# A change to a kernel

A Trainium2 kernel in Tile for eight cores. Each change is traced through the code before it is run; then its result is given, and at the end why.

## The inputs

From the reference program:

~~~python
D_MODEL = 1024
BATCH = 1
SEQ = 256
DEPTH = 1
D_MIX = D_MODEL
ATT_WIDTH = D_MIX // 2
RET_WIDTH = D_MIX - ATT_WIDTH
ATT_HEADS = 8
ATT_KV_HEADS = 2
ATT_HEAD_DIM = ATT_WIDTH // ATT_HEADS
IDX_HEADS = 4
IDX_DIM = 64
TOPK_MAX = 256
Q_BLOCK = 128
RET_HEADS = 4
RET_HEAD_DIM = RET_WIDTH // RET_HEADS
RET_CHUNK = 128
ROPE_BASE = 10000.0
N_BUCKETS = 32
MAX_DISTANCE = 128
N_EXPERTS = 32
TOP_K = 4
D_FF = D_MODEL
SWIGLU_ALPHA = 1.702
SWIGLU_LIMIT = 7.0
MOE_BLOCK = 256
LN_EPS = 1e-5
DN_ALPHA = (2 * DEPTH) ** 0.25
DN_BETA = (8 * DEPTH) ** -0.25
IN_SPLITS = (ATT_WIDTH, ATT_KV_HEADS * ATT_HEAD_DIM, ATT_KV_HEADS * ATT_HEAD_DIM,
             IDX_HEADS * IDX_DIM, IDX_DIM, IDX_HEADS,
             RET_WIDTH, RET_WIDTH, RET_WIDTH, RET_WIDTH)
D_IN = sum(IN_SPLITS)
kernel_name = "dsa_retention_hybrid_moe_deepnorm"
_drawn_inputs = setup_float32
def setup_float32(seed: int = 0) -> dict:
    key = jax.random.key(0)
    ks = jax.random.split(key, 20)
    f32 = jnp.float32
    D = D_MODEL
    nrm = lambda k, s: jax.random.normal(k, s, f32)
    col_scale = np.ones((D_IN,), np.float32)
    offs = np.concatenate([[0], np.cumsum(IN_SPLITS)])
    for j in (2, 8):
        col_scale[offs[j]:offs[j + 1]] = DN_BETA
    w_in = nrm(ks[3], (DEPTH, D, D_IN)) * D ** -0.5 * jnp.asarray(col_scale)
    return {
        "x": nrm(ks[0], (BATCH, SEQ, D)),
        "c": nrm(ks[1], (BATCH, D)),
        "rel_bias": nrm(ks[2], (N_BUCKETS, ATT_HEADS)) * 0.5,
        "w_ada": nrm(ks[4], (DEPTH, D, 6 * D)) * D ** -0.5 * 0.2,
        "b_ada": nrm(ks[5], (DEPTH, 6 * D)) * 0.01,
        "w_in": w_in,
        "ret_norm_g": 1.0 + 0.05 * nrm(ks[6], (DEPTH, RET_WIDTH)),
        "w_out": nrm(ks[7], (DEPTH, D_MIX, D)) * D_MIX ** -0.5 * DN_BETA,
        "ln1_g": 1.0 + 0.05 * nrm(ks[8], (DEPTH, D)),
        "ln1_b": 0.01 * nrm(ks[9], (DEPTH, D)),
        "w_router": nrm(ks[10], (DEPTH, D, N_EXPERTS)) * D ** -0.5,
        "b_router": 0.01 * nrm(ks[11], (DEPTH, N_EXPERTS)),
        "w_gate_up": nrm(ks[12], (DEPTH, N_EXPERTS, D, 2 * D_FF)) * D ** -0.5 * DN_BETA,
        "b_gate_up": 0.01 * nrm(ks[13], (DEPTH, N_EXPERTS, 2 * D_FF)),
        "w_down": nrm(ks[14], (DEPTH, N_EXPERTS, D_FF, D)) * D_FF ** -0.5 * DN_BETA,
        "b_down": 0.01 * nrm(ks[15], (DEPTH, N_EXPERTS, D)),
        "ln2_g": 1.0 + 0.05 * nrm(ks[16], (DEPTH, D)),
        "ln2_b": 0.01 * nrm(ks[17], (DEPTH, D)),
    }
def setup_float32(seed=0):
    import zlib
    import numpy as np
    out = dict(_drawn_inputs(seed))
    spreads = {}
    factors = {'b_ada': 4.021,
     'ret_norm_g': 4.169,
     'ln1_b': 4.172,
     'b_router': 7.644,
     'b_gate_up': 25.749,
     'b_down': 8.0,
     'ln2_b': 5.761,
     'rel_bias': 2.757}
    for name, (base, spread) in spreads.items():
        noise = np.random.default_rng([zlib.crc32(name.encode()), seed]).standard_normal(out[name].shape)
        drawn = base * np.exp(spread * noise) if base else spread * noise
        out[name] = __import__('jax').numpy.asarray(drawn.astype(out[name].dtype))
    for name, factor in factors.items():
        out[name] = (out[name] * factor).astype(out[name].dtype)
    return out
def setup_inputs():
    return {k: jnp.asarray(v).astype(jnp.bfloat16) for k, v in setup_float32(0).items()}
~~~

## The kernel

This version passes the check below. Parts that the changes do not touch are left out, as marked.

~~~python
import math
from contextlib import ExitStack
import ml_dtypes
import numpy as np
import concourse.tile as tile
from concourse import bass, mybir
F32 = mybir.dt.float32
BF = mybir.dt.bfloat16
I32 = mybir.dt.int32
ACT = mybir.ActivationFunctionType
ALU = mybir.AluOpType
AXX = mybir.AxisListType.X
AX = ("core_a", "core_b", "hbm")
G8 = [list(range(8))]
NEG = -1.0e30
TAKEN = -3.0e38
ALPHA = 2.0 ** 0.25
EPS = 1e-5
EPS_A = EPS / (ALPHA * ALPHA)
KB = 1024
ET = mybir.EngineType
def input_shard_spec():
    return {
        "c": (None, AX),
        "w_ada": (None, AX, None),
        "w_out": (None, None, AX),
        "w_gate_up": (None, AX, None, None),
        "b_gate_up": (None, AX, None),
        "w_down": (None, AX, None, None),
        "b_down": (None, AX, None),
    }
def _bucket(n):
    n = np.maximum(n, 0)
    nf = np.maximum(n, 1).astype(np.float32)
    large = 16 + (np.log(nf / np.float32(16)) / np.float32(math.log(128 / 16)) * np.float32(16)).astype(np.int32)
    return np.where(n < 16, n, np.minimum(large, 31))
def _constants():
    bf = ml_dtypes.bfloat16
    inv = 1.0 / (10000.0 ** (np.arange(0, 128, 2, dtype=np.float32) / 128))
    ang = np.arange(256, dtype=np.float32)[None, :] * inv[:, None]
    cos, sin = np.cos(ang), np.sin(ang)
    p = np.arange(128)
    m4 = 0.25 * (p[:, None] % 32 == p[None, :] % 32)
    su = np.zeros((128, 2, 32), np.float32)
    for u in range(2):
        su[p, u, 16 * u + p % 16] = 1.0
    wide = np.concatenate([np.concatenate([cos, cos]), np.concatenate([-sin, sin])], 1)
    hot = np.zeros((32, 512), np.float32)
    k = np.arange(256)
    hot[_bucket(255 - k), k] = 1.0
    q_of = p // 32
    q4 = np.zeros((8, 128), np.float32)
    q4[:4] = q_of[None, :] == np.arange(4)[:, None]
    ind = np.zeros((8, 2, 128), np.float32)
    for e in range(4):
        ind[e, e // 2, (e % 2) * 64:(e % 2) * 64 + 64] = 1.0
    core, small = [], []
    for r in range(8):
        g = 1.0 - 2.0 ** (-5.0 - (r // 2))
        ti = (r % 2) * 128 + np.arange(128)
        tj = np.arange(256)
        d = ti[None, :] - tj[:, None]
        dec = np.where(d >= 0, np.exp(np.maximum(d, 0) * math.log(g)), 0.0) * 128.0 ** -0.5
        dec = dec.reshape(2, 128, 128).transpose(1, 0, 2).reshape(128, 256)
        sel = np.zeros((128, 240), np.float32)
        sel[16 * r + np.arange(16), 112 + np.arange(16)] = 1.0
        core.append(np.concatenate([wide, dec, sel, m4, su.reshape(128, 64)], 1))
        sg = np.zeros((8, 128), np.float32)
        sg[r] = 1.0
        small.append(np.concatenate([q4, ind.reshape(8, 256), sg], 1))
    return hot.astype(bf), np.stack(core).astype(bf), np.stack(small).astype(bf)
class _Region:
    def __init__(self, pool, start, size):
        self.pool, self.at, self.end = pool, start, start + size
    def __call__(self, name, shape, dtype):
        n = int(np.prod(shape[1:])) * (4 if dtype == F32 else 2)
        t = self.pool.tile(list(shape), dtype, name=name, offset=self.at, tag=name)
        self.at += (n + 31) // 32 * 32
        assert self.at <= self.end, (name, self.at - self.end)
        return t
def kernel(tc, ins, outs):
    nc = tc.nc
    pid = nc.partition_id()
    hot_c, core_c, small_c = _constants()
    hot_d = nc.inline_tensor(hot_c, name="hot_c")
    core_d = nc.inline_tensor(core_c, name="core_c")
    small_d = nc.inline_tensor(small_c, name="small_c")
    V, S, P, PE, SP = nc.vector, nc.scalar, nc.gpsimd, nc.tensor, nc.sync
    mm = PE.matmul
    with tc.sbuf_pool(name="sb", bufs=1) as pool, tc.psum_pool(name="ps", bufs=1) as pp, tc.tile_pool(name="dr", bufs=1, space=bass.MemoryType.DRAM) as dp:
        def at(name, shape, dtype, off):
            return pool.tile(list(shape), dtype, name=name, offset=off, tag=name)
        early = _Region(pool, 96 * KB, 32 * KB)
        mid = _Region(pool, 128 * KB, 16 * KB)
        late = _Region(pool, 144 * KB, 32 * KB)
        perm = _Region(pool, 176 * KB, 212800 - 188 * KB)
        WORK = 212800 - 12 * KB
        work = _Region(pool, WORK, 12 * KB)
        def bank(tag, shape, dtype=F32, bufs=None):
            n = {"A": 2, "B": 4, "C": 2}[tag]
            return pp.tile(list(shape), dtype, name="ps" + tag, tag=tag, bufs=n)
        order = ExitStack()
        order.enter_context(tc.manual_schedule(engines={ET.PE, ET.DVE, ET.Activation, ET.Pool, ET.SP}))
        stream = []
        def ld(out, in_, size):
            d = SP.dma_start(out=out, in_=in_)
            if len(stream) < 4:
                stream.append((d, 0))
                return
            total = size
            for o, n in reversed(stream):
                total += n
                if total > 4 * 256 * KB:
                    tc.add_manual_dep(
                        d.ins, o.ins.name,
                        mybir.DependencyInfo(mybir.DependencyClass.Sync, mybir.DependencyReason.DATA), reason="pace")
                    break
            stream.append((d, size))
# ... lines 119 to 123 left out
        hot = late("hot", [32, 512], BF)
# ... lines 125 to 128 left out
        S.dma_start(out=relb[:], in_=ins["rel_bias"][:, :])
        S.dma_start(out=hot[:], in_=hot_d[:, :])
        S.dma_start(out=vrow[16:64, :], in_=ins["b_ada"].rearrange("o (k p) -> (o k) p", p=128))
        S.dma_start(out=vrow[0:8, :], in_=ins["ln1_g"].rearrange("o (k p) -> (o k) p", p=128))
        S.dma_start(out=vrow[8:16, :], in_=ins["ln1_b"].rearrange("o (k p) -> (o k) p", p=128))
        S.dma_start(out=vrow[64:128, :], in_=ins["b_gate_up"].rearrange("o e (k p) -> (o e k) p", p=128))
        wi = early("wi", [128, 8, 324], BF)
        win = ins["w_in"][0]
        def load_cols(dst, lo, n):
            src = win[:, lo:lo + n] if isinstance(lo, int) else win[:, bass.ds(lo, n)]
            m = 4 if n > 64 else 8
            for i in range(0, 8, m):
                ld(dst[:, i:i + m, :], src[i * 128:(i + m) * 128, :].rearrange("(k p) c -> p k c", p=128), 256 * KB)
        for i in range(2):
            ld(wi[:, 4 * i:4 * i + 4, :], win[i * 512:(i + 1) * 512, 768:1092].rearrange("(k p) c -> p k c", p=128), 324 * KB)
        wqk = early("wqk", [128, 8, 128], BF)
        wtm = early("wtm", [128, 8, 196], BF)
        wqr = early("wqr", [128, 8, 128], BF)
        wkr = early("wkr", [128, 8, 128], BF)
        wgr = mid("wgr", [128, 8, 128], BF)
        kv = pid // 4
        hd = pid // 2
        half = pid % 2
        load_cols(wqk[:, :, 0:64], pid * 64, 64)
        load_cols(wqk[:, :, 64:128], kv * 64 + 512, 64)
        load_cols(wtm[:, :, 0:64], kv * 64 + 640, 64)
        load_cols(wkr[:], hd * 128 + 1604, 128)
        load_cols(wqr[:], hd * 128 + 1092, 128)
        load_cols(wtm[:, :, 68:196], hd * 128 + 2116, 128)
        load_cols(wgr[:], hd * 128 + 2628, 128)
        epack = early("epack", [128, 768], BF)
        wide, dec = epack[:, 0:512], epack[:, 512:768]
        ld(epack[:], core_d[bass.ds(pid, 1), :, 0:768].rearrange("o p f -> (o p) f"), 192 * KB)
        for i in range(2, 6):
            ld(wada[:, i * 1024:(i + 1) * 1024], ins["w_ada"][0, :, i * 1024:(i + 1) * 1024], 256 * KB)
        xs = late("xs", [128, 2, 128], BF)
        woA = late("woA", [64, 8, 128], BF)
# ... lines 166 to 168 left out
        ppack = perm("ppack", [128, 432], BF)
        core, m4, su = ppack[:, 0:240], ppack[:, 240:368], ppack[:, 368:432]
        small = perm("small", [8, 512], BF)
        gn_col = perm("gn_col", [128, 1], BF)
        ln2r = perm("ln2r", [4, 4, 256], BF)
        bdn = perm("bdn", [4, 1024], BF)
        ld(woA[:], ins["w_out"][0, 0:512, :].rearrange("(r p) c -> p r c", p=64), 256 * KB)
        ld(woR[:], ins["w_out"][0, 512:1024, :].rearrange("(r p) c -> p r c", p=128), 256 * KB)
        ld(wrt[:], ins["w_router"][0].rearrange("(k p) e -> p k e", p=128), 128 * KB)
        ld(ppack[:], core_d[bass.ds(pid, 1), :, 768:1200].rearrange("o p f -> (o p) f"), 112 * KB)
        ld(small[:], small_d[bass.ds(pid, 1), :, :].rearrange("o p f -> (o p) f"), 8 * KB)
        gu_off, dn_off = (0, 48, 96, 144), (32, 80, 128, 32)
        gu, dn = [None] * 4, [None] * 4
        def load_gu(e):
            gu[e] = at("gu%d" % e, [128, 8, 2048], BF, gu_off[e] * KB)
            src = ins["w_gate_up"][0, e].rearrange("(k p) f -> p k f", p=128)
            for i in range(8):
                for j in range(2):
                    ld(gu[e][:, i, j * 1024:(j + 1) * 1024], src[:, i, j * 1024:(j + 1) * 1024], 256 * KB)
        def load_dn(ea, eb):
            for e in (ea, eb):
                dn[e] = at("dn%d" % e, [128, 8, 1024], BF, dn_off[e] * KB)
# ... lines 191 to 207 left out
        P.affine_select(out=ident[:], in_=ident[:], pattern=[[1, 128]], compare_op=ALU.is_equal, fill=0.0, base=0, channel_multiplier=-1)
        eps_t = perm("eps_t", [128, 3], F32)
# ... lines 210 to 216 left out
        P.affine_select(out=causal[:, 128:256], in_=causal[:, 128:256], pattern=[[-1, 128]], compare_op=ALU.is_ge, fill=NEG, base=0, channel_multiplier=1)
        identf = late("identf", [128, 128], F32)
        P.memset(identf[:], 1.0)
        P.affine_select(out=identf[:], in_=identf[:], pattern=[[1, 128]], compare_op=ALU.is_equal, fill=0.0, base=0, channel_multiplier=-1)
        upper = late("upper", [128, 128], BF)
        P.memset(upper[:], 1.0)
        P.affine_select(out=upper[:], in_=upper[:], pattern=[[1, 128]], compare_op=ALU.is_gt, fill=0.0, base=0, channel_multiplier=-1)
        ones = late("ones", [128, 128], BF)
        P.memset(ones[:], 1.0)
        iota = perm("iota", [128, 64], F32)
        P.iota(iota[:], pattern=[[1, 64]], base=0, channel_multiplier=0, allow_small_or_imprecise_dtypes=True)
        rw = late("rw", [128, 2, 40], F32)
        P.memset(rw[:], -2.0e30)
        def rsqrt(out, var, which):
            S.activation(out=out, in_=var, func=ACT.Ln, bias=eps_t[:, which:which + 1], scale=1.0)
            S.activation(out=out, in_=out, func=ACT.Exp, scale=-0.5)
        gotM = work("gotM", [128, 8, 16], F32)
        gotF = work("gotF", [128, 8, 32], F32)
        agR = work("agR", [128, 8, 128], BF)
        agA = work("agA", [64, 8, 256], BF)
        rFw = work("rF", [128, 8, 140], F32)
        rF, rS = rFw[:, :, 0:128].bitcast(BF), rFw[:, :, 128:140]
        talk = ExitStack()
        cc = talk.enter_context(tc.collective(replica_groups=G8, shared_outs=[gotM[:], gotF[:], agR[:], agA[:], rFw[:]], sems=5))
        sems = list(cc.sems)
        def gather(dst, src, i):
            return cc.remote_dma_broadcast_einops(dst[:], src, remote_sem=sems[i], repeat="R p f -> S p R f")
        sil = perm("sil", [128, 4], F32)
        sc2 = perm("sc2", [128, 2], BF)
        S.activation(out=sil[:, 0:1], in_=c_col[:], func=ACT.Exp, scale=-1.0)
        V.tensor_scalar(out=sil[:, 0:1], in0=sil[:, 0:1], scalar1=1.0, scalar2=None, op0=ALU.add)
        V.reciprocal(out=sil[:, 1:2], in_=sil[:, 0:1])
        V.tensor_tensor(out=sil[:, 2:3], in0=sil[:, 1:2], in1=c_col[:], op=ALU.mult)
        V.tensor_copy(out=sc2[:, 0:1], in_=sil[:, 2:3])
        V.tensor_tensor(out=sc2[:, 1:2], in0=sil[:, 2:3], in1=sc2[:, 0:1], op=ALU.subtract)
        mods = perm("mods", [128, 48], F32)
        def mod_partial(lo, n, nm):
            ps = bank("C", [128, n, 2])
            for j in range(n):
                mm(ps[:, j, :], lhsT=wada[:, (lo + j) * 128:(lo + j + 1) * 128], rhs=sc2[:], start=True, stop=True)
            return ps, late("pay" + nm, [128, n], F32)
        ps, payM = mod_partial(0, 16, "a")
        V.tensor_reduce(out=payM[:], in_=ps[:], axis=AXX, op=ALU.add)
        inc = gather(gotM, payM[:], 0)
        cc.wait_inc(sems[0], inc, acquire=[gotM[:]])
        xT = []
        for b in range(2):
# ... lines 264 to 268 left out
        V.tensor_copy(out=xs[:], in_=x_sb[:, :, bass.ds(pid * 128, 128)])
# ... lines 270 to 272 left out
        V.tensor_copy(out=vt[:], in_=vps[:])
        g1c, b1c, bada, bgu = vt[:, 0:8], vt[:, 8:16], vt[:, 16:64], vt[:, 64:128]
        rb = late("rb", [32, 128], BF)
        V.tensor_copy(out=rb[:], in_=relb[:, bass.ds(pid, 1)].to_broadcast([32, 128]))
        ps = bank("C", [128, 512])
        mm(ps[:], lhsT=rb[:], rhs=hot[:], start=True, stop=True)
        S.copy(out=tab[:, 0:256], in_=ps[:, 0:256])
        skew = dp.tile([129 * 512], BF, name="skew")
        P.dma_start(out=skew[0:65536].rearrange("(p f) -> p f", f=512), in_=tab[:])
        P.tensor_copy(out=wtm[:, :, 64:68], in_=wi[:, :, 320:324])
        bias = []
# ... lines 284 to 289 left out
        P.dma_start(out=gn_col[:], in_=ins["ret_norm_g"][:, bass.ds(hd * 128, 128)].rearrange("o p -> p o"))
        P.dma_start(out=brt[:], in_=ins["b_router"][:, :])
        for j, nm in enumerate(("ln1_g", "ln1_b", "ln2_g", "ln2_b")):
            P.dma_start(out=ln2r[:, j, :], in_=ins[nm].rearrange("o (q c) -> (o q) c", q=4))
        P.dma_start(out=bdn[:], in_=ins["b_down"][0])
        pick = early("pick", [8, 8, 128], F32)
        P.memset(pick[:], 1.0)
        P.affine_select(out=pick[:], in_=pick[:], pattern=[[1, 8], [0, 128]], compare_op=ALU.is_equal, fill=0.0, base=0, channel_multiplier=-1)
        V.tensor_reduce(out=mods[:, 0:16], in_=gotM[:].rearrange("p r j -> p j r"), axis=AXX, op=ALU.add)
        V.tensor_tensor(out=mods[:, 0:16], in0=mods[:, 0:16], in1=bada[:, 0:16], op=ALU.add)
        sca = perm("sca", [128, 8], F32)
        V.tensor_scalar(out=sca[:], in0=mods[:, 8:16], scalar1=1.0, scalar2=None, op0=ALU.add)
        hT = mid("hT", [128, 8, 256], BF)
        for k in (0, 4, 1, 5, 2, 6, 3, 7):
# ... lines 304 to 306 left out
            else:
                S.activation(out=hT[:, k, :], in_=src, func=ACT.Identity, scale=sca[:, k:k + 1], bias=mods[:, k:k + 1])
        def proj_t(parts, tag="B"):
            ps = bank(tag, [128, 256])
            for i, k in enumerate((0, 4, 1, 5, 2, 6, 3, 7)):
                for lo, w in parts:
                    n = w.shape[2]
                    mm(ps[lo:lo + n, :], lhsT=w[:, k, :], rhs=hT[:, k, :], start=(i == 0), stop=(i == 7), skip_group_check=True)
            return ps
        kiT = late("kiT", [128, 256], BF)
        ps = proj_t([(0, wi[:, :, 256:320]), (64, wi[:, :, 256:320])])
        S.copy(out=kiT[:], in_=ps[:])
# ... lines 319 to 352 left out
        m8 = [late("m8_%d" % u, [128, 8], F32) for u in range(2)]
        def select(times):
            for _ in range(times):
                for u in (1, 0):
                    V.max(out=m8[u][:], in_=acc[u][:])
                for u in (1, 0):
                    V.match_replace(out=acc[u][:], in_to_replace=m8[u][:], in_values=acc[u][:], imm_value=TAKEN)
        qT = late("qT", [64, 256], BF)
        kT = late("kT", [64, 256], BF)
        ps = proj_t([(0, wqk[:, :, 0:64]), (64, wqk[:, :, 64:128])])
        S.copy(out=qT[:], in_=ps[0:64, :])
        S.copy(out=kT[:], in_=ps[64:128, :])
        krT = late("krT", [128, 256], BF)
        qrT = late("qrT", [128, 128], BF)
        tmp = [late("rt%d" % i, [128, 256], F32) for i in range(2)]
        own = bass.ds(half * 128, 128)
        lg = [late("lg%d" % u, [128, 128 * (u + 1)], F32) for u in range(2)]
        select(3)
        for w, dst, cut, n in ((wkr, krT, slice(0, 256), 256), (wqr, qrT, own, 128)):
            pa = proj_t([(0, w[:])])
            pb = proj_t([(0, w[:, :, 64:128]), (64, w[:, :, 0:64])])
            S.copy(out=tmp[0][:, 0:n], in_=pa[:, cut])
            S.copy(out=tmp[1][:, 0:n], in_=pb[:, cut])
            P.tensor_tensor(out=tmp[0][:, 0:n], in0=tmp[0][:, 0:n], in1=wide[:, 0:256][:, cut], op=ALU.mult)
            P.tensor_tensor(out=tmp[1][:, 0:n], in0=tmp[1][:, 0:n], in1=wide[:, 256:512][:, cut], op=ALU.mult)
            P.tensor_tensor(out=dst[:], in0=tmp[0][:, 0:n], in1=tmp[1][:, 0:n], op=ALU.add)
            if n == 256:
                for u in (1, 0):
                    m = 128 * (u + 1)
                    ps = bank("C", [128, m])
                    mm(ps[:], lhsT=qT[:, u * 128:(u + 1) * 128], rhs=kT[:, 0:m], start=True, stop=True)
                    S.activation(out=lg[u][:], in_=ps[:], func=ACT.Identity, scale=0.125)
        for u in (1, 0):
            P.tensor_tensor(out=lg[u][:], in0=lg[u][:], in1=bias[u][:], op=ALU.add)
        psF, payF = mod_partial(16, 32, "f")
        select(3)
        V.tensor_reduce(out=payF[:], in_=psF[:], axis=AXX, op=ALU.add)
        incF = gather(gotF, payF[:], 1)
        vr = late("vr", [128, 2, 128], BF)
        for u in range(2):
            ps = bank("A", [128, 128])
            for k in range(8):
                mm(ps[:], lhsT=hT[:, k, u * 128:(u + 1) * 128], rhs=wtm[:, k, 68:196], start=(k == 0), stop=(k == 7))
            S.copy(out=vr[:, u, :], in_=ps[:])
        pg = proj_t([(0, wgr[:])])
        sg = late("sg", [128, 2, 128], F32)
        S.activation(out=sg[:, 0, :], in_=pg[:, own], func=ACT.Exp, scale=-1.0)
        S.activation(out=sg[:, 1, :], in_=sg[:, 0, :], func=ACT.Ln, bias=eps_t[:, 2:3], scale=1.0)
        S.activation(out=sg[:, 1, :], in_=sg[:, 1, :], func=ACT.Exp, scale=-1.0)
        sT = bank("B", [128, 2, 128])
        for j in range(2):
            mm(sT[:, j, :], lhsT=krT[:, j * 128:(j + 1) * 128], rhs=qrT[:], start=True, stop=True)
        select(2)
        sm = [late("sm%d" % u, [128, 4], F32) for u in range(2)]
        pbs = [late("pb%d" % u, [128, 128 * (u + 1)], BF) for u in range(2)]
        for u in (1, 0):
            V.tensor_scalar(out=acc[u][:], in0=acc[u][:], scalar1=-2.0e38, scalar2=NEG, op0=ALU.is_gt, op1=ALU.mult)
            V.tensor_tensor(out=lg[u][:], in0=lg[u][:], in1=acc[u][:], op=ALU.add)
            V.tensor_reduce(out=sm[u][:, 0:1], in_=lg[u][:], axis=AXX, op=ALU.max, negate=True)
            S.activation(out=lg[u][:], in_=lg[u][:], func=ACT.Exp, bias=sm[u][:, 0:1], scale=1.0, accum_out=sm[u][:, 1:2])
        att = late("att", [128, 2, 128], BF)
        V.tensor_tensor(out=att[:], in0=sT[:], in1=dec.rearrange("p (j i) -> p j i", j=2), op=ALU.mult)
        po = bank("B", [128, 128])
        for j in range(2):
            mm(po[:], lhsT=att[:, j, :], rhs=vr[:, j, :], start=(j == 0), stop=(j == 1))
        for u in (1, 0):
            V.reciprocal(out=sm[u][:, 2:3], in_=sm[u][:, 1:2])
            V.tensor_scalar(out=pbs[u][:], in0=lg[u][:], scalar1=sm[u][:, 2:3], scalar2=None, op0=ALU.mult)
        st = late("rst", [128, 6], F32)
        mv = late("rmv", [128, 4], F32)
        V.bn_stats(out=st[:], in_=po[:])
        V.bn_aggr(out=mv[:, 0:2], in_=st[:])
        payA = late("payA", [64, 256], BF)
        pTs = []
        for u in (1, 0):
# ... lines 428 to 430 left out
            pT = late("pT%d" % u, [128, u + 1, 128], BF)
            S.copy(out=pT[:], in_=pt_ps[:])
            pTs.append(pT)
            if u:
                rsqrt(mv[:, 2:3], mv[:, 1:2], 0)
        nrm = late("nrm", [128, 128], BF)
        V.tensor_scalar(out=nrm[:], in0=po[:], scalar1=mv[:, 0:1], scalar2=mv[:, 2:3], op0=ALU.subtract, op1=ALU.mult)
        V.scalar_tensor_tensor(out=sg[:, 0, :], in0=sg[:, 1, :], scalar=gn_col[:], in1=pg[:, own], op0=ALU.mult, op1=ALU.mult)
        pa = bank("C", [64, 256])
        for u in (1, 0):
            for j in range(u + 1):
                mm(pa[:, u * 128:(u + 1) * 128], lhsT=vtm[:, j, :], rhs=pTs[1 - u][:, j, :], start=(j == 0), stop=(j == u))
        S.copy(out=payA[:], in_=pa[:])
        pr = bank("B", [128, 128], BF)
        PE.transpose(pr[:], nrm[:], ident[:])
        payR = late("payR", [128, 128], BF)
        V.tensor_tensor(out=payR[:], in0=pr[:], in1=sg[:, 0, :], op=ALU.mult)
        def keep_warm(n, ps=None, busy=None):
            ps = ps or bank("B", [128, 8, 64])
            for _ in range(n):
                mm(ps[:].rearrange("p a b -> p (a b)"), lhsT=ident[:], rhs=z[:, 0, 0:512] if busy is None else busy, start=True, stop=True)
        old = x_sb[:, 0, 0:512]
        incA = gather(agA, payA[:], 2)
        incR = gather(agR, payR[:], 3)
        cc.wait_inc(sems[1], incF, acquire=[gotF[:]])
        cc.wait_inc(sems[2], incA, acquire=[agA[:]])
        cc.wait_inc(sems[3], incR, acquire=[agR[:]])
        V.tensor_reduce(out=mods[:, 16:48], in_=gotF[:].rearrange("p r j -> p j r"), axis=AXX, op=ALU.add)
        V.tensor_tensor(out=mods[:, 16:48], in0=mods[:, 16:48], in1=bada[:, 16:48], op=ALU.add)
# ... lines 460 to 464 left out
        ps = bank("C", [8, 2, 128])
        for i in range(2):
            PE.transpose(ps[:, i, :], gates[:, i * 8:i * 8 + 8], identf[:])
        V.tensor_copy(out=grows[:], in_=ps[:])
        keep_warm(3, None, old)
        smallf = late("smallf", [8, 128], F32)
        V.tensor_copy(out=smallf[:], in_=small[:, 384:512])
        garow = late("garow", [128, 128], F32)
        ps = bank("C", [128, 128])
        mm(ps[:], lhsT=smallf[:], rhs=grows[:, 0, :], start=True, stop=True)
        V.tensor_copy(out=garow[:], in_=ps[:])
# ... lines 476 to 478 left out
        V.tensor_scalar(out=acol[:], in0=mods[:, 32:40], scalar1=1.0, scalar2=None, op0=ALU.add)
        V.tensor_tensor(out=bcol[:], in0=acol[:], in1=b1c, op=ALU.mult)
        V.tensor_tensor(out=bcol[:], in0=bcol[:], in1=mods[:, 24:32], op=ALU.add)
        V.tensor_tensor(out=acol[:], in0=acol[:], in1=g1c, op=ALU.mult)
        ps = bank("B", [128, 2, 128])
        for u in range(2):
            for h in range(8):
                mm(ps[:, u, :], lhsT=agA[:, h, u * 128:(u + 1) * 128], rhs=woA[:, h, :], start=(h == 0), stop=False)
            for h in range(4):
                mm(ps[:, u, :], lhsT=agR[:, 2 * h + u, :], rhs=woR[:, h, :], start=False, stop=(h == 3))
        rpx = late("rpx", [128, 140], F32)
        rp = rpx[:, 0:128].bitcast(BF).rearrange("p (u f) -> p u f", u=2)
        rst = rpx[:, 128:140].rearrange("p (u s) -> p u s", u=2)
        rt = tmp[0][:].rearrange("p (u f) -> p u f", u=2)
        for u in range(2):
            V.tensor_tensor(out=rt[:, u, :], in0=ps[:, u, :], in1=garow[:], op=ALU.mult)
            V.tensor_tensor(out=rp[:, u, :], in0=rt[:, u, :], in1=xs[:, u, :], op=ALU.add)
            V.bn_stats(out=rst[:, u, :], in_=rp[:, u, :])
        inc = gather(rFw, rpx[:], 4)
        lnr = perm("lnr", [128, 2, 256], BF)
        ln1r = late("ln1r", [128, 2, 256], BF)
# ... lines 500 to 506 left out
        for n in range(2):
# ... lines 508 to 510 left out
            S.copy(out=gfb0[:, n * 512:(n + 1) * 512], in_=ps[:].rearrange("p k f -> p (k f)"))
        cc.wait_inc(sems[4], inc, acquire=[rFw[:]])
        talk.close()
        for e in range(4):
# ... lines 515 to 519 left out
        for u in range(2):
            mv = late("lmv%d" % u, [128, 4], F32)
            V.bn_aggr(out=mv[:, 0:2], in_=rS[:, :, 6 * u:6 * u + 6])
            rsqrt(mv[:, 2:3], mv[:, 1:2], 1)
            mvs.append(mv)
            if u == 1:
                V.tensor_scalar(out=mv[:, 3:4], in0=mv[:, 0:1], scalar1=mv[:, 2:3], scalar2=-1.0, op0=ALU.mult, op1=ALU.mult)
                S.activation(out=z[:, 1, 0:512].rearrange("p (r f) -> p r f", r=4), in_=rF[:, 0:4, 128:256], func=ACT.Identity, scale=mv[:, 2:3], bias=mv[:, 3:4])
        mv = mvs[0]
        V.tensor_scalar(out=z[:, 0, :].rearrange("p (r f) -> p r f", r=8), in0=rF[:, :, 0:128], scalar1=mv[:, 0:1], scalar2=mv[:, 2:3], op0=ALU.subtract, op1=ALU.mult)
        mv = mvs[1]
        V.tensor_scalar(out=z[:, 1, 512:1024].rearrange("p (r f) -> p r f", r=4), in0=rF[:, 4:8, 128:256], scalar1=mv[:, 0:1], scalar2=mv[:, 2:3], op0=ALU.subtract, op1=ALU.mult)
        keep_warm(6, None, agR[:, 0:4, :].rearrange("p r f -> p (r f)"))
# ... lines 533 to 541 left out
        sel = late2("sel", [128, 2, 32], BF)
# ... lines 543 to 551 left out
        V.tensor_copy(out=rw[:, :, 0:32], in_=lps[:])
# ... lines 553 to 559 left out
        V.tensor_scalar(out=rz[:, 0, :], in0=r8[:, :, 0], scalar1=-1.0, scalar2=None, op0=ALU.mult)
        for u in range(2):
            S.activation(out=rl[:, u, :], in_=rw[:, u, 0:32], func=ACT.Exp, bias=rz[:, 0, u:u + 1], scale=1.0)
        S.copy(out=x1[:], in_=px[:])
        P.tensor_tensor(out=x1[:], in0=x1[:], in1=ln1r[:, 0, :], op=ALU.mult)
        P.tensor_tensor(out=x1[:], in0=x1[:], in1=ln1r[:, 1, :], op=ALU.add)
# ... lines 566 to 568 left out
        V.tensor_scalar(out=sel[:], in0=rw[:, :, 0:32], scalar1=-2.0e38, scalar2=None, op0=ALU.is_lt)
# ... lines 570 to 576 left out
        V.tensor_scalar(out=place[:], in0=sel[:, :, mine], scalar1=-4096.0, scalar2=4096.0, op0=ALU.mult, op1=ALU.add)
        V.tensor_tensor(out=place[:], in0=place[:], in1=pos_ps[:, :, mine], op=ALU.add)
# ... lines 579 to 586 left out
        V.tensor_tensor(out=gate[:], in0=rl[:], in1=sel[:], op=ALU.mult)
        most = perm("most", [1, 1], I32)
        V.tensor_reduce(out=most[:], in_=cnt_ps[0:1, mine], axis=AXX, op=ALU.max)
        V.tensor_reduce(out=rz[:, 1, :], in_=gate[:], axis=AXX, op=ALU.add)
        V.reciprocal(out=rz[:, 2, :], in_=rz[:, 1, :])
        V.tensor_tensor(out=mg[:], in0=gate[:, :, mine], in1=rz[:, 2, :].unsqueeze(2).to_broadcast([128, 2, 4]), op=ALU.mult)
        for u in range(2):
            P.tensor_tensor(out=ohg[:, u], in0=oh[:, u], in1=mg[:, u, :].unsqueeze(2).to_broadcast([128, 4, 64]), op=ALU.mult)
        xg = perm("xg", [128, 8, 256], BF)
        def gather_tokens(pr, tag, engines):
            cols = slice(128 * pr, 128 * pr + 128)
            for b in range(2):
# ... lines 599 to 611 left out
        ps = bank("C", [128, 2, 2, 128], BF)
        for pr in range(2):
            for u in range(2):
                PE.transpose(ps[:, pr, u, :], ohg[:, u, 2 * pr:2 * pr + 2, :].rearrange("p e s -> p (e s)"), ident[:])
        V.tensor_copy(out=pt[:], in_=ps[:])
# ... lines 617 to 619 left out
        load_dn(2, 3)
        def hidden_mm(e):
            gp = bank("B", [128, 8, 64])
            up = bank("B", [128, 8, 64])
            for k in range(8):
                for t, lo in ((gp, 0), (up, 8)):
                    for f in range(8):
                        mm(t[:, f, :], lhsT=gu[e][:, k, (lo + f) * 128:(lo + f + 1) * 128], rhs=xg[:, k, e * 64:(e + 1) * 64], start=(k == 0 and f == 0), stop=(k == 7), skip_group_check=True)
            return gp, up
        def hidden_act(h, e, gp, up, ac=None):
            w = [pool.tile([128, 8, 64], BF, name="w%d" % i, tag="w%d" % i, offset=WORK + i * 2 * KB, bufs=2) for i in range(3)]
            ac = ac or pool.tile([128, 8, 64], BF, name="ac", tag="ac%d" % h, offset=WORK + (6 + h) * KB)
# ... lines 632 to 640 left out
            return ac
        def hidden(e, h, ac=None):
            return hidden_act(h, e, *hidden_mm(e), ac)
        def down_half(yp, pr, acts, lo, n, half):
            if half == 0 and pr == 0:
                mm(yp, lhsT=small[0:4, 128 + pr * 128:128 + (pr + 1) * 128], rhs=bdn[:, lo:lo + n], start=True, stop=False, skip_group_check=True)
            for k in range(4 * half, 4 * half + 4):
                for h in range(2):
                    mm(yp[h * 64:(h + 1) * 64, :], lhsT=acts[h][:, k, :], rhs=dn[2 * pr + h][:, k, lo:lo + n], start=False, stop=(k == 7), skip_group_check=True)
        def down(yp, pr, acts, lo, n):
            for half in range(2):
                down_half(yp, pr, acts, lo, n, half)
# ... lines 653 to 666 left out
        P.tensor_copy(out=gfb[:], in_=gfb0[:])
        m4f = tail("m4f", [128, 128], F32)
        P.tensor_copy(out=m4f[:], in_=m4)
# ... lines 670 to 681 left out
        yo = spill("yo", [64, 256], BF)
        def spill_pass(i):
            flat = [t[:].rearrange("p a b -> p (a b)") for t in spare]
            V.tensor_scalar(out=pk[:], in0=place[:], scalar1=-64.0 * i, scalar2=None, op0=ALU.add)
# ... lines 686 to 743 left out
        ypb = [bank("B", [128, 512]) for _ in range(2)]
        def down_bias(n):
            mm(ypb[n][:], lhsT=small[0:4, 256:384], rhs=bdn[:].rearrange("p (a n c) -> p n a c", a=2, n=2)[:, n], start=True, stop=False, skip_group_check=True)
        for n in range(2):
# ... lines 748 to 759 left out
        incs = {}
        def combine_and_send(q):
            lo = 256 * q
            part = slice(q // 2 * 256, q // 2 * 256 + 256)
            for u in range(2):
                mm(cps[q % 2][u][:, part], lhsT=pt[:, 1, u, :], rhs=y1[:, lo:lo + 256], start=False, stop=(q >= 2), skip_group_check=True)
            V.tensor_copy(out=ysb[:, q, 0, :], in_=cps[q % 2][0][:, part])
            S.copy(out=ysb[:, q, 1, :], in_=cps[q % 2][1][:, part])
            for j in ((), (), (2, 0, 1), (3,))[q]:
                incs[j] = cc.remote_dma_broadcast_einops(
                    ra[:, j].rearrange("p u c -> p (u c)"), ysb[:, j].rearrange("p u c -> p (u c)"),
                    remote_sem=sems[j], rearrange="R (S a) c -> S (R a) c")
            keep_warm((0, 2, 2, 0)[q], warm)
# ... lines 773 to 785 left out
        for q in range(4):
            if q == 3:
                keep_warm(2, warm)
            cc.wait_inc(sems[q], incs[q], acquire=[ra[:, q]])
            for u in range(2):
                mm(r2[32 * q:32 * q + 32, :], lhsT=su[:, 32 * u:32 * u + 32], rhs=ra[:, q, u, :], start=False, stop=(u == 1), skip_group_check=True)
# ... lines 792 to 811 left out
        for q in range(4):
            cc.wait_inc(sems[4 + q], incs[q], acquire=[fin[:, q]])
            (SP, S)[q % 2].dma_start(out=outs[0][0][:, q * 256:(q + 1) * 256].rearrange("(u p) c -> p u c", p=128), in_=fin[:, q])
        talk.close()
        order.close()
~~~

## The check

Each version is built for the chip and then run in the instruction-level simulator with its race detector on. The run must end, and the outputs must be finite and agree with the reference within bounds. A version can fail by a data race, a semaphore race, a deadlock, NaN or inf, wrong values, a read of memory that it has not written, or a refusal by the build. The simulator fills memory that was never written with NaN and refuses most reads of bytes that still belong to an earlier tile. Tile gives a tile its slot at its first write; tiles of one tag take their slots in the order in which the code first writes them, while other ready work may be reordered; a deadlock over slots is found when the kernel is built. The race detector takes semaphore waits and drains, with what follows from them, as order. Queue order serves between TensorE's matmuls and transposes, except in the row-tile case below; on another engine it does not order a compute instruction's write after an earlier compute instruction's read, whatever the distance. It also counts as data races, when nothing orders them, two engines on one PSUM bank and 32-partition quadrant, reads included; two matmuls from different row tiles of one tiling mode into one bank and quadrant; and two Pool instructions in which different Q7 cores both read or both write the same 16 partitions, the cores being counted from each operand's start partition. A wait on an engine's compute instruction covers its earlier compute instructions. Most reads of SBUF or PSUM bytes last written under another tensor's name are refused, padding included.

## Change 1, to the kernel above

~~~diff
--- before.py
+++ after.py
@@ -4,6 +4,7 @@
 import numpy as np
 import concourse.tile as tile
 from concourse import bass, mybir
+from concourse.replica_groups import get_hbm_peer
 F32 = mybir.dt.float32
 BF = mybir.dt.bfloat16
 I32 = mybir.dt.int32
@@ -54,21 +55,21 @@
     ind = np.zeros((8, 2, 128), np.float32)
     for e in range(4):
         ind[e, e // 2, (e % 2) * 64:(e % 2) * 64 + 64] = 1.0
-    core, small = [], []
+    core, small, decay = [], [], []
     for r in range(8):
         g = 1.0 - 2.0 ** (-5.0 - (r // 2))
-        ti = (r % 2) * 128 + np.arange(128)
-        tj = np.arange(256)
-        d = ti[None, :] - tj[:, None]
-        dec = np.where(d >= 0, np.exp(np.maximum(d, 0) * math.log(g)), 0.0) * 128.0 ** -0.5
-        dec = dec.reshape(2, 128, 128).transpose(1, 0, 2).reshape(128, 256)
+        cols = np.zeros((128, 4))
+        cols[:, 0] = 128.0 ** -0.5 * g ** -p
+        cols[:, 1] = 128.0 ** -0.5 * g ** -(p + 128.0)
+        cols[:, 2] = EPS * g ** (-2.0 * (p + 128.0 * (r % 2)))
+        decay.append(cols)
         sel = np.zeros((128, 240), np.float32)
         sel[16 * r + np.arange(16), 112 + np.arange(16)] = 1.0
-        core.append(np.concatenate([wide, dec, sel, m4, su.reshape(128, 64)], 1))
+        core.append(np.concatenate([wide, sel, m4, su.reshape(128, 64)], 1))
         sg = np.zeros((8, 128), np.float32)
         sg[r] = 1.0
         small.append(np.concatenate([q4, ind.reshape(8, 256), sg], 1))
-    return hot.astype(bf), np.stack(core).astype(bf), np.stack(small).astype(bf)
+    return hot.astype(bf), np.stack(core).astype(bf), np.stack(small).astype(bf), np.stack(decay).astype(np.float32)
 class _Region:
     def __init__(self, pool, start, size):
         self.pool, self.at, self.end = pool, start, start + size
@@ -81,9 +82,10 @@
 def kernel(tc, ins, outs):
     nc = tc.nc
     pid = nc.partition_id()
-    hot_c, core_c, small_c = _constants()
+    hot_c, core_c, small_c, decay_c = _constants()
     hot_d = nc.inline_tensor(hot_c, name="hot_c")
     core_d = nc.inline_tensor(core_c, name="core_c")
+    decay_d = nc.inline_tensor(decay_c, name="decay_c")
     small_d = nc.inline_tensor(small_c, name="small_c")
     V, S, P, PE, SP = nc.vector, nc.scalar, nc.gpsimd, nc.tensor, nc.sync
     mm = PE.matmul
@@ -142,23 +144,21 @@
         for i in range(2):
             ld(wi[:, 4 * i:4 * i + 4, :], win[i * 512:(i + 1) * 512, 768:1092].rearrange("(k p) c -> p k c", p=128), 324 * KB)
         wqk = early("wqk", [128, 8, 128], BF)
-        wtm = early("wtm", [128, 8, 196], BF)
-        wqr = early("wqr", [128, 8, 128], BF)
-        wkr = early("wkr", [128, 8, 128], BF)
-        wgr = mid("wgr", [128, 8, 128], BF)
+        wtm = early("wtm", [128, 8, 68], BF)
+        w1 = early("w1", [128, 8, 128], BF)
+        w2 = early("w2", [128, 8, 128], BF)
         kv = pid // 4
         hd = pid // 2
         half = pid % 2
         load_cols(wqk[:, :, 0:64], pid * 64, 64)
         load_cols(wqk[:, :, 64:128], kv * 64 + 512, 64)
         load_cols(wtm[:, :, 0:64], kv * 64 + 640, 64)
-        load_cols(wkr[:], hd * 128 + 1604, 128)
-        load_cols(wqr[:], hd * 128 + 1092, 128)
-        load_cols(wtm[:, :, 68:196], hd * 128 + 2116, 128)
-        load_cols(wgr[:], hd * 128 + 2628, 128)
-        epack = early("epack", [128, 768], BF)
-        wide, dec = epack[:, 0:512], epack[:, 512:768]
-        ld(epack[:], core_d[bass.ds(pid, 1), :, 0:768].rearrange("o p f -> (o p) f"), 192 * KB)
+        load_cols(w2[:], hd * 128 + half * 1024 + 1604, 128)
+        load_cols(w1[:], hd * 128 + half * 1024 + 1092, 128)
+        wide = early("wide", [128, 512], BF)
+        ld(wide[:], core_d[0, :, 0:512], 128 * KB)
+        decay = early("decay", [128, 4], F32)
+        ld(decay[:], decay_d[bass.ds(pid, 1), :, :].rearrange("o p f -> (o p) f"), 16 * KB)
         for i in range(2, 6):
             ld(wada[:, i * 1024:(i + 1) * 1024], ins["w_ada"][0, :, i * 1024:(i + 1) * 1024], 256 * KB)
         xs = late("xs", [128, 2, 128], BF)
@@ -175,7 +175,7 @@
         ld(woA[:], ins["w_out"][0, 0:512, :].rearrange("(r p) c -> p r c", p=64), 256 * KB)
         ld(woR[:], ins["w_out"][0, 512:1024, :].rearrange("(r p) c -> p r c", p=128), 256 * KB)
         ld(wrt[:], ins["w_router"][0].rearrange("(k p) e -> p k e", p=128), 128 * KB)
-        ld(ppack[:], core_d[bass.ds(pid, 1), :, 768:1200].rearrange("o p f -> (o p) f"), 112 * KB)
+        ld(ppack[:], core_d[bass.ds(pid, 1), :, 512:944].rearrange("o p f -> (o p) f"), 112 * KB)
         ld(small[:], small_d[bass.ds(pid, 1), :, :].rearrange("o p f -> (o p) f"), 8 * KB)
         gu_off, dn_off = (0, 48, 96, 144), (32, 80, 128, 32)
         gu, dn = [None] * 4, [None] * 4
@@ -228,7 +228,7 @@
         rw = late("rw", [128, 2, 40], F32)
         P.memset(rw[:], -2.0e30)
         def rsqrt(out, var, which):
-            S.activation(out=out, in_=var, func=ACT.Ln, bias=eps_t[:, which:which + 1], scale=1.0)
+            S.activation(out=out, in_=var, func=ACT.Ln, bias=which, scale=1.0)
             S.activation(out=out, in_=out, func=ACT.Exp, scale=-0.5)
         gotM = work("gotM", [128, 8, 16], F32)
         gotF = work("gotF", [128, 8, 32], F32)
@@ -236,8 +236,11 @@
         agA = work("agA", [64, 8, 256], BF)
         rFw = work("rF", [128, 8, 140], F32)
         rF, rS = rFw[:, :, 0:128].bitcast(BF), rFw[:, :, 128:140]
+        F = mid("F", [128, 7, 128], BF)
+        X = mid("X", [128, 2, 256], BF)
+        P.memset(F[:, 5, :], 0.0)
         talk = ExitStack()
-        cc = talk.enter_context(tc.collective(replica_groups=G8, shared_outs=[gotM[:], gotF[:], agR[:], agA[:], rFw[:]], sems=5))
+        cc = talk.enter_context(tc.collective(replica_groups=G8, shared_outs=[gotM[:], gotF[:], agR[:], agA[:], rFw[:], F[:]], sems=6))
         sems = list(cc.sems)
         def gather(dst, src, i):
             return cc.remote_dma_broadcast_einops(dst[:], src, remote_sem=sems[i], repeat="R p f -> S p R f")
@@ -363,45 +366,59 @@
         S.copy(out=qT[:], in_=ps[0:64, :])
         S.copy(out=kT[:], in_=ps[64:128, :])
         krT = late("krT", [128, 256], BF)
-        qrT = late("qrT", [128, 128], BF)
-        tmp = [late("rt%d" % i, [128, 256], F32) for i in range(2)]
-        own = bass.ds(half * 128, 128)
+        qrT = late("qrT", [128, 256], BF)
+        ta = [mid("ta%d" % i, [128, 256], F32) for i in range(2)]
+        tb = [early("tb%d" % i, [128, 256], F32) for i in range(2)]
+        prod = late("prod", [128, 256], F32)
         lg = [late("lg%d" % u, [128, 128 * (u + 1)], F32) for u in range(2)]
         select(3)
-        for w, dst, cut, n in ((wkr, krT, slice(0, 256), 256), (wqr, qrT, own, 128)):
+        sg = late("sg", [128, 256], F32)
+        for i, (w, dst) in enumerate(((w2, krT), (w1, qrT))):
             pa = proj_t([(0, w[:])])
             pb = proj_t([(0, w[:, :, 64:128]), (64, w[:, :, 0:64])])
-            S.copy(out=tmp[0][:, 0:n], in_=pa[:, cut])
-            S.copy(out=tmp[1][:, 0:n], in_=pb[:, cut])
-            P.tensor_tensor(out=tmp[0][:, 0:n], in0=tmp[0][:, 0:n], in1=wide[:, 0:256][:, cut], op=ALU.mult)
-            P.tensor_tensor(out=tmp[1][:, 0:n], in0=tmp[1][:, 0:n], in1=wide[:, 256:512][:, cut], op=ALU.mult)
-            P.tensor_tensor(out=dst[:], in0=tmp[0][:, 0:n], in1=tmp[1][:, 0:n], op=ALU.add)
-            if n == 256:
+            S.copy(out=ta[i][:], in_=pa[:])
+            S.copy(out=tb[i][:], in_=pb[:])
+            both = (prod, ta[1])[i]
+            P.tensor_tensor(out=both[:], in0=ta[i][:], in1=wide[:, 0:256], op=ALU.mult)
+            P.tensor_tensor(out=tb[i][:], in0=tb[i][:], in1=wide[:, 256:512], op=ALU.mult)
+            P.tensor_tensor(out=dst[:], in0=both[:], in1=tb[i][:], op=ALU.add)
+            if i == 0:
                 for u in (1, 0):
                     m = 128 * (u + 1)
                     ps = bank("C", [128, m])
                     mm(ps[:], lhsT=qT[:, u * 128:(u + 1) * 128], rhs=kT[:, 0:m], start=True, stop=True)
                     S.activation(out=lg[u][:], in_=ps[:], func=ACT.Identity, scale=0.125)
+        for u in range(2):
+            ps = bank("A", [128, 128])
+            for k in range(8):
+                mm(ps[:], lhsT=hT[:, k, u * 128:(u + 1) * 128], rhs=w1[:, k, :], start=(k == 0), stop=(k == 7))
+            S.copy(out=F[:, 3 + u, :], in_=ps[:])
+            if u == 0:
+                S.copy(out=X[:, 1, 0:128], in_=ps[:])
+        S.activation(out=sg[:], in_=ta[0][:], func=ACT.Exp, scale=-1.0)
+        S.activation(out=sg[:], in_=sg[:], func=ACT.Ln, bias=eps_t[:, 2:3], scale=1.0)
+        S.activation(out=sg[:], in_=sg[:], func=ACT.Exp, scale=-1.0)
+        P.tensor_tensor(out=X[:, 1, 128:256], in0=sg[:, 0:128], in1=ta[0][:, 0:128], op=ALU.mult)
+        P.tensor_tensor(out=F[:, 6, :], in0=sg[:, 128:256], in1=ta[0][:, 128:256], op=ALU.mult)
+        sT = bank("B", [128, 3, 128])
+        mm(sT[:, 0:2, :].rearrange("p a b -> p (a b)"), lhsT=krT[:, 0:128], rhs=qrT[:], start=True, stop=True)
+        mm(sT[:, 2, :], lhsT=krT[:, 128:256], rhs=qrT[:, 128:256], start=True, stop=True)
+        S.activation(out=X[:, 0, 128:256], in_=sT[:, 2, :], func=ACT.Identity, scale=decay[:, 1:2])
+        S.activation(out=X[:, 0, 0:128], in_=sT[:, 1, :], func=ACT.Identity, scale=decay[:, 0:1])
+        P.affine_select(out=X[:, 0, 128:256], in_=X[:, 0, 128:256], pattern=[[1, 128]], compare_op=ALU.is_ge, fill=0.0, base=0, channel_multiplier=-1)
+        for arm in tc.SwitchCoreId([ET.Pool], n=128):
+            peer = get_hbm_peer(arm.pa)
+            cc.remote_dma(
+                F[:, 1:3, :].rearrange("p a b -> p (a b)"), X[:, arm.logical % 2, :], remote_sem=sems[5],
+                pid=peer.peer_pid, routing_id=peer.peer_routing_id, dma_engine_mask=peer.peer_dma_mask)
+        S.activation(out=F[:, 0, :], in_=sT[:, 0, :], func=ACT.Identity, scale=decay[:, 0:1])
+        P.affine_select(out=F[:, 0, :], in_=F[:, 0, :], pattern=[[1, 128]], compare_op=ALU.is_ge, fill=0.0, base=0, channel_multiplier=-1)
         for u in (1, 0):
             P.tensor_tensor(out=lg[u][:], in0=lg[u][:], in1=bias[u][:], op=ALU.add)
         psF, payF = mod_partial(16, 32, "f")
         select(3)
         V.tensor_reduce(out=payF[:], in_=psF[:], axis=AXX, op=ALU.add)
         incF = gather(gotF, payF[:], 1)
-        vr = late("vr", [128, 2, 128], BF)
-        for u in range(2):
-            ps = bank("A", [128, 128])
-            for k in range(8):
-                mm(ps[:], lhsT=hT[:, k, u * 128:(u + 1) * 128], rhs=wtm[:, k, 68:196], start=(k == 0), stop=(k == 7))
-            S.copy(out=vr[:, u, :], in_=ps[:])
-        pg = proj_t([(0, wgr[:])])
-        sg = late("sg", [128, 2, 128], F32)
-        S.activation(out=sg[:, 0, :], in_=pg[:, own], func=ACT.Exp, scale=-1.0)
-        S.activation(out=sg[:, 1, :], in_=sg[:, 0, :], func=ACT.Ln, bias=eps_t[:, 2:3], scale=1.0)
-        S.activation(out=sg[:, 1, :], in_=sg[:, 1, :], func=ACT.Exp, scale=-1.0)
-        sT = bank("B", [128, 2, 128])
-        for j in range(2):
-            mm(sT[:, j, :], lhsT=krT[:, j * 128:(j + 1) * 128], rhs=qrT[:], start=True, stop=True)
         select(2)
         sm = [late("sm%d" % u, [128, 4], F32) for u in range(2)]
         pbs = [late("pb%d" % u, [128, 128 * (u + 1)], BF) for u in range(2)]
@@ -410,11 +427,12 @@
             V.tensor_tensor(out=lg[u][:], in0=lg[u][:], in1=acc[u][:], op=ALU.add)
             V.tensor_reduce(out=sm[u][:, 0:1], in_=lg[u][:], axis=AXX, op=ALU.max, negate=True)
             S.activation(out=lg[u][:], in_=lg[u][:], func=ACT.Exp, bias=sm[u][:, 0:1], scale=1.0, accum_out=sm[u][:, 1:2])
-        att = late("att", [128, 2, 128], BF)
-        V.tensor_tensor(out=att[:], in0=sT[:], in1=dec.rearrange("p (j i) -> p j i", j=2), op=ALU.mult)
+        cc.wait_inc(sems[5], 16, acquire=[F[:, 1:3, :]])
+        def slot(i):
+            return F[:, bass.ds(i, 1), :].rearrange("p o f -> p (o f)")
         po = bank("B", [128, 128])
-        for j in range(2):
-            mm(po[:], lhsT=att[:, j, :], rhs=vr[:, j, :], start=(j == 0), stop=(j == 1))
+        mm(po[:], lhsT=slot(half), rhs=slot(half * 2 + 1), start=True, stop=False)
+        mm(po[:], lhsT=F[:, 2, :], rhs=slot(half * -1 + 5), start=False, stop=True)
         for u in (1, 0):
             V.reciprocal(out=sm[u][:, 2:3], in_=sm[u][:, 1:2])
             V.tensor_scalar(out=pbs[u][:], in0=lg[u][:], scalar1=sm[u][:, 2:3], scalar2=None, op0=ALU.mult)
@@ -432,10 +450,9 @@
             S.copy(out=pT[:], in_=pt_ps[:])
             pTs.append(pT)
             if u:
-                rsqrt(mv[:, 2:3], mv[:, 1:2], 0)
+                rsqrt(mv[:, 2:3], mv[:, 1:2], decay[:, 2:3])
         nrm = late("nrm", [128, 128], BF)
         V.tensor_scalar(out=nrm[:], in0=po[:], scalar1=mv[:, 0:1], scalar2=mv[:, 2:3], op0=ALU.subtract, op1=ALU.mult)
-        V.scalar_tensor_tensor(out=sg[:, 0, :], in0=sg[:, 1, :], scalar=gn_col[:], in1=pg[:, own], op0=ALU.mult, op1=ALU.mult)
         pa = bank("C", [64, 256])
         for u in (1, 0):
             for j in range(u + 1):
@@ -444,7 +461,7 @@
         pr = bank("B", [128, 128], BF)
         PE.transpose(pr[:], nrm[:], ident[:])
         payR = late("payR", [128, 128], BF)
-        V.tensor_tensor(out=payR[:], in0=pr[:], in1=sg[:, 0, :], op=ALU.mult)
+        V.scalar_tensor_tensor(out=payR[:], in0=pr[:], scalar=gn_col[:], in1=slot(half * 4 + 2), op0=ALU.mult, op1=ALU.mult)
         def keep_warm(n, ps=None, busy=None):
             ps = ps or bank("B", [128, 8, 64])
             for _ in range(n):
@@ -489,7 +506,7 @@
         rpx = late("rpx", [128, 140], F32)
         rp = rpx[:, 0:128].bitcast(BF).rearrange("p (u f) -> p u f", u=2)
         rst = rpx[:, 128:140].rearrange("p (u s) -> p u s", u=2)
-        rt = tmp[0][:].rearrange("p (u f) -> p u f", u=2)
+        rt = ta[1][:].rearrange("p (u f) -> p u f", u=2)
         for u in range(2):
             V.tensor_tensor(out=rt[:, u, :], in0=ps[:, u, :], in1=garow[:], op=ALU.mult)
             V.tensor_tensor(out=rp[:, u, :], in0=rt[:, u, :], in1=xs[:, u, :], op=ALU.add)
@@ -520,7 +537,7 @@
         for u in range(2):
             mv = late("lmv%d" % u, [128, 4], F32)
             V.bn_aggr(out=mv[:, 0:2], in_=rS[:, :, 6 * u:6 * u + 6])
-            rsqrt(mv[:, 2:3], mv[:, 1:2], 1)
+            rsqrt(mv[:, 2:3], mv[:, 1:2], eps_t[:, 1:2])
             mvs.append(mv)
             if u == 1:
                 V.tensor_scalar(out=mv[:, 3:4], in0=mv[:, 0:1], scalar1=mv[:, 2:3], scalar2=-1.0, op0=ALU.mult, op1=ALU.mult)
~~~

### Trace

**1. Hunks in order.**
- Import of `get_hbm_peer`.
- `_constants`: `dec` leaves `core_c` (1200 to 944 columns). `decay_c` [8,128,4] is new.
- Loads: `wtm` shrinks to 68 columns. `w1`, `w2`, `wide`, `decay` are in `early`; `wqr`, `wkr`, `wgr`, `epack` go.
- `ppack` source becomes 512:944.
- `rsqrt` takes a bias AP.
- `F` [128,7,128] and `X` [128,2,256] are new in `mid`. `F[:,5]` is zeroed. `F` joins `shared_outs`; sems go 5 to 6.
- Retention: new `ta` (mid), `tb` (early), `prod`; three score blocks in one B bank; a pairwise `cc.remote_dma` in `tc.SwitchCoreId` on `sems[5]`.
- `po`, the rsqrt bias, `payR`, `rt` and the later `rsqrt` call change.

**2. Column offsets.** `core_c` rows are 512 + 240 + 128 + 64 = 944, so 512:944 is 432 columns, the width of `ppack`. `wide` is identical on all cores, so reading `core_d[0, :, 0:512]` is right. For half 0, `w2` starts at 1604 (k) and `w1` at 1092 (q). For half 1 the additional 1024 gives 2628 (the gate) and 2116 (v). The even core of a pair therefore holds q and k, the odd one v and gate, for the same `hd`. The old offsets agree.

**3. Who holds which slot?** Even core: `sT[0]` = k0·q0, `sT[1]` = k0·q1, `sT[2]` = k1·q1. `X[:,0]` carries blocks 1 and 2, and `F[:,0]` block 0. Odd core: `F[:,3]`, `F[:,4]` = v0, v1; `F[:,6]` = gate of tokens 128–255; `X[:,1]` = v0 and the gate of tokens 0–127. The peer's `X[:, arm.logical % 2]` lands in `F[:,1:3]`.
- Even `po`: slot 0 (k0q0) with slot 1 (v0), then `F[:,2]` (gate) with slot 5 (zeros). The second product adds 0 provided the gate is finite.
- Odd `po`: slot 1 (k0q1) with slot 3 (v0), then `F[:,2]` (k1q1) with slot -1+5 = 4 (v1).
- `payR`: even slot 2, odd slot 6; both are [feature, token], as `pr` is.
All match the retention sum.

**4. Is the decay algebra right?** The old weight is g^(i−j)/√128. The new weights are g^(−j)/√128 with j on partitions, `cols[:,0]` for keys 0–127 and `cols[:,1]` for 128–255. Each query row is thus scaled by g^(−i). The normalisation removes the scale if eps is multiplied by g^(−2i); `cols[:,2]` uses i = p + 128·(r%2), with `po` rows being the core's own tokens. For r=0, g = 0.96875; the worst pair of values is on r=1, where g^(−255) is about 3.3e3 and eps about 1e2. No overflow. The masks: f − p ≥ 0 keeps query ≥ key on both diagonal blocks, and block 1 needs none. The values agree.

**5. Can the unused half go non-finite?** On even cores `sg` is computed from k, through Exp, Ln(1+·), Exp(−·); projections are of order ten at most, so it is finite. Odd cores compute scores from v and gate, also finite. Multiplication by zero in `F[:,5]` is then 0, and `P.memset(F[:, 5, :], 0.0)` writes it before use.

**6. PSUM.** `sT` is 3·128·4 = 1536 bytes, one bank. The first matmul writes 256 columns with `start=True`, the second 128 others. Per the Trainium skill on PSUM, `first_mm` clears bits over the bank but not the data, and neither product is accumulated into later. ScalarE alone reads `sT`, after the matmuls, by tile dependencies. B tags run pa, pb, pa, pb, `sT`, `po`: the fifth takes the first `pa`'s slot, already copied by `S.copy(out=ta[0])`. `pg`, which lived until `payR`, is gone. No slot cycle appears.

**7. Elementwise order.** `ta[0]` is written by ScalarE, read by Pool into `prod`, by Exp, and by two gate products; it is not overwritten, which is why `prod` exists. `ta[1]` is multiplied in place and later reused as `rt`, after `qrT` consumed it; VectorE's first `rt` write follows Pool's read by a tracked WAR dependency. Pool operands all start at partition 0, so each Q7 core keeps its own 16 partitions. Pool reads no PSUM: scores pass through ScalarE into `X` and `F` first.

**8. The exchange.** `X[:,0]` is written by two activations and an affine_select; `X[:,1]` by `S.copy` and Pool. The remote DMA reads its half afterwards as a tracked read. Target bytes `F[:,1:3]` have no local writer, so a peer's write can meet only local reads. Those come after `cc.wait_inc(sems[5], 16, acquire=[F[:, 1:3, :]])`. One peer sends once, and no other increment goes to `sems[5]`. Does a send depend on a receive? No: both sends precede both waits on Pool's program, so no cycle closes. Peers 2k and 2k+1 share an HBM stack by the architecture page, which is the pair sharing `hd`. Physical numbering is handled by `arm.pa` and `arm.logical`.

**9. Dynamic slots.** `slot(half)` is a register-offset read over `F`, so dependencies must cover its possible slots. Slots 0, 3, 4, 5 and 6 have local writers, 1 and 2 the acquire. `half * -1 + 5` evaluates to 5 or 4, in range. Whether the builder bounds a negative factor, or accepts local writes into a shared output, is not decided by printed lines. Operands are legal: matmul inputs in bf16 SBUF, `payR` with one PSUM input and a `[128,1]` scalar.

**10. Space and later reuse.** `early`: −2048 (`wtm`) −1536 (`epack`) +1024 +32 +2048 = −480 bytes. `late`: +256 (`qrT`) −2048 +1024 −512 (`vr`) −512 (`att`), smaller. `mid`: −2048 +1792 +1024 +2048 = +2816; with `hT` 4096 the visible sum is 8960 of 16384, though left-out lines may add tiles. `mid` becomes `dn2` at `load_dn(2, 3)`, later than the last reads of `F`, `X` and `rt`. `decay` lies under `gu2` and is read slightly later than `dec` was; the load merely waits.

**11. Removed readers.** `own`, `tmp`, `pg`, `vr` and `att` have no printed reader left. `gn_col` now scales `payR` directly, and each `rsqrt` caller passes an AP.

**12. Weighing.** No printed line yields a certain fault. The riskiest new access is the read of `F[:,1:3]` written by the peer, closed by the `sems[5]` wait with its acquire. The remaining doubt is build acceptance of the switch, the partly local shared tensor and `mid` space. The forecast is a pass.

Verdict before the run: it passes the check (chance of passing: 69 in 100).

### Result

The version was refused by the build.

~~~text
AssertionError: In a pool, same tags must have the same bufs, align_bytes and offset, but bufs 2 != 1 or align_bytes 32 != 32 or offset 202560 != 118912 for w1
~~~

## Trying a fix

The message says that one tag of one pool, w1, was given two sets of properties: bufs 2 against 1, and offset 202560 against 118912. The align_bytes agree at 32. In `hidden_act`, `name="w%d" % i, tag="w%d" % i` yields w0, w1 and w2 with `bufs=2`. WORK is 212800 - 12288 = 200512, so w1 stands at 200512 + 2048 = 202560. The change added `w1 = early("w1", ...)`; `_Region` uses the name as the tag in the same SBUF pool, whose default is `bufs=1`. Its offset, 118912, lies in the early region, 98304 to 131072. The added `early("w2", ...)` repeats the slip, since `hidden_act` places w2 at 204608. A repair must give both weight tiles tags of their own. Renaming them where they are allocated leaves the expert tiles and every use of the Python variables alone.

~~~diff
--- before.py
+++ after.py
@@ -146,6 +146,6 @@
         wqk = early("wqk", [128, 8, 128], BF)
         wtm = early("wtm", [128, 8, 68], BF)
-        w1 = early("w1", [128, 8, 128], BF)
-        w2 = early("w2", [128, 8, 128], BF)
+        w1 = early("wret1", [128, 8, 128], BF)
+        w2 = early("wret2", [128, 8, 128], BF)
         kv = pid // 4
         hd = pid // 2
~~~

Both retention weights get tags that no printed tile uses, and w1 and w2 return to `hidden_act` alone. Shapes, order and offsets stay, so the early region still needs 480 bytes less than before the change. The patch itself adds no access. The build stopped at the first clash, so it may hide another: the switch arms, the negative slot factor or a local write into shared `F`. These leave a moderate risk; a pass is more likely. Chance of passing: 70 in 100.

The patched version passed the check.

The run confirms the cause and the new tags; the patched version was not run on a chip. The patch cures the fault: both weight tiles keep their shapes, order and offsets, and the change is kept whole, without added order. The rename of `w2` was not tested alone. The pass also removes the forecast's doubts over the mid total, the switch arms, the slot factor and local writes into `F`, as far as the check goes.

## Why change 1 failed

Within one pool, tiles of one tag must agree in `bufs`, `align_bytes` and `offset`. The rule comes from the message, and the build applies it to the names that `_Region.__call__` passes as `tag=name` as much as to formatted tags such as `"w%d" % i`. Before the change the retention's query, key and gate weights were called `wqr`, `wkr` and `wgr`, which no formatted tag printed here yields.

On a chip. The build refuses this version, so no program exists and nothing reaches a chip.

The trace in hindsight. No step compared the new names with existing tags. Step 1 listed "`w1`, `w2`, `wide`, `decay` are in `early`" and step 10 counted the bytes of `early`. Both `tag=name` in `_Region` and `tag="w%d" % i` in `hidden_act` were printed. Step 12's "No printed line yields a certain fault" was therefore false.

Step 8's deadlock reasoning, "both sends precede both waits on Pool's program", is also wrong. By default `cc.wait_inc` executes nothing; it makes later accesses of the acquired `F[:, 1:3, :]`, here the `po` matmuls and the `payR` product, wait for the count. No printed input of the sends depends on those, so the conclusion of no cycle stands.

Step 6 says that `pg` "lived until `payR`". That is false but harmless: before the change its last reader was the `V.scalar_tensor_tensor` into `sg[:, 0, :]`, and `payR` read `pr` and `sg`.

The byte counts of step 10, −480 in `early` and +2816 in `mid`, recount correctly.

To carry over. When a change adds tiles whose helper uses the name as the tag, compare the new names with every tag of the same pool, with formatted tags such as `"w%d" % i` expanded. Where a tag is shared, `bufs`, `align_bytes` and `offset` must agree.
